# A change to a kernel

A Trainium2 kernel in raw Bass. Each change is traced through the code before it is run; then its result is given, and at the end why.

## The inputs

From the reference program:

~~~python
D_MODEL = 1024
BATCH = 1
SEQ = 256
DEPTH = 1
N_MEM = 256
SC_WIDTH = D_MODEL
SC_KERNEL = 3
CF_WIDTH = D_MODEL
CF_KERNEL = 31
XA_HEADS = 4
XA_HEAD_DIM = D_MODEL // XA_HEADS
PEER_HEADS = 8
PEER_NKEYS = 128
PEER_TOPK = 16
PEER_QDIM = 256
PEER_HALF = PEER_QDIM // 2
PEER_EXPERTS = PEER_NKEYS * PEER_NKEYS
PEER_CHUNK = 128
IN_COLS = 3 * SC_WIDTH + 2 * CF_WIDTH + 2 * D_MODEL
EPS = 1e-6
N_HEADS_A = 8
N_KV_A = 2
HEAD_DIM_A = 64
WINDOW = 128
BLOCK = 128
N_HEADS_B = 8
QK_NOPE = 64
QK_ROPE = 32
V_DIM_B = 64
Q_LORA = 256
KV_LORA = 128
ROPE_THETA = 10000.0
D_FF = 4 * D_MODEL
WIDTH_A = N_HEADS_A * HEAD_DIM_A
WIDTH_B = N_HEADS_B * V_DIM_B
KV_WIDTH_A = N_KV_A * HEAD_DIM_A
Q_HEAD_B = QK_NOPE + QK_ROPE
KV_HEAD_B = QK_NOPE + V_DIM_B
SPLITS = (D_MODEL, D_MODEL, WIDTH_A, KV_WIDTH_A, KV_WIDTH_A, Q_LORA, KV_LORA, QK_ROPE)
D_IN = int(sum(SPLITS))
SPLIT_IDX = tuple(int(i) for i in np.cumsum(SPLITS)[:-1])
_drawn_inputs = setup_inputs
def setup_inputs(seed=0):
    out = dict(first_inputs(seed))
    for name, value in second_inputs(seed + 1).items():
        if name != "x":
            out[name + "_2"] = value
    return out
def setup_inputs(seed=0):
    import zlib
    import numpy as np
    out = dict(_drawn_inputs(seed))
    spreads = {}
    factors = {'cf_b_pw1': 2.769,
     'cf_ln_g': 2.745,
     'cf_ln_b': 2.704,
     'norm_xa_g': 5.932,
     'norm_mem_g': 4.809,
     'q_a_norm_2': 7.439,
     'kv_a_norm_2': 4.657,
     'post_norm_mix_2': 3.743,
     'pre_norm_mlp_2': 12.825,
     'post_norm_mlp_2': 16.539,
     'sinks_2': 5.993}
    for name, (base, spread) in spreads.items():
        noise = np.random.default_rng([zlib.crc32(name.encode()), seed]).standard_normal(out[name].shape)
        drawn = base * np.exp(spread * noise) if base else spread * noise
        out[name] = __import__('jax').numpy.asarray(drawn.astype(out[name].dtype))
    for name, factor in factors.items():
        out[name] = (out[name] * factor).astype(out[name].dtype)
    return out
~~~

## The kernel

This version passes the check below. Parts that the changes do not touch are left out, as marked.

~~~python
from contextlib import ExitStack
import concourse.bass as bass
from concourse import mybir
F32, F32R, BF16 = mybir.dt.float32, mybir.dt.float32r, mybir.dt.bfloat16
I32, U32 = mybir.dt.int32, mybir.dt.uint32
ALU = mybir.AluOpType
ACT = mybir.ActivationFunctionType
AX = mybir.AxisListType.X
P = 128
SEQ = 256
D = 1024
DT = D // P
NC = SEQ // P
EPS = 1e-6
SCK, CFK = 3, 31
XH, XHD = 4, 256
PH, NKEYS, TOPK = 8, 128, 16
HA, HDA, KVA = 8, 64, 2
HB, NOPE, ROPE = 8, 64, 32
QHB, KVHB = NOPE + ROPE, 128
FF = 4096
RING, SLOT = 3, 2048
LEAD = 2
PAIRS = PH // 2
# ... lines 25 to 30 stand in the diff
C2 = 0.0019350051879882812
C3 = TWO_PI - C1 - C2
PI_IN = 3.1415925
HALF_PI = 1.5707963267948966
ROUND = 12582912.0
LOWEST = -3.0e38
# ... lines 37 to 41 left out
VEC_AT, NVEC = {}, 0
# ... lines 43 to 46 left out
CONST_AT, NCONST = {}, 0
# ... lines 48 to 50 left out
def plan():
    p = []
    def add(weight, blocks, name, per, engine, first=0):
        for n, b in enumerate(blocks):
            p.append((weight, b, [(name, first + n * per + j) for j in range(per)], engine))
    def other(name, n, engine, first=0):
        p.append((None, 0, [(name, first + i) for i in range(n)], engine))
# ... lines 58 to 70 left out
    add("w_mix_out", range(4), "mix", 2, "dve")
    add("w_q", range(4), "q", 2, "dve")
    other("xpv", XH, "dve")
    add("w_xo", range(4), "xo", 2, "dve")
    for pair in range(PAIRS):
        add("w_peer_q", [2 * pair, 2 * pair + 1], "pq", 2, "act", 4 * pair)
# ... lines 77 to 83 stand in the diff
    add("w_in_2", [8, 9], "qa", 2, "act")
    p.append(("w_kv_b_2", 0, [("kn", i) for i in range(HB)] + [("vb", i) for i in range(4)], "act"))
    other("krot", 1, "dve")
    p.append(("w_q_b_2", 0, [("qb", i) for i in range(HB)], "act"))
    for i in range(HA + HB + 3):
        if i >= 3:
            other(("apv", "bpv")[(i - 3) // HA], 1, "dve", (i - 3) % HA)
# ... lines 91 to 97 left out
    for half in range(2):
# ... lines 99 to 101 left out
PLAN = plan()
LOADS = [(weight, b) for weight, b, _, _ in PLAN if weight]
LOAD_AT = {key: i for i, key in enumerate(LOADS)}
# ... lines 105 to 107 left out
LOAD_OF = {tile: LOAD_AT[weight, b] for weight, b, tiles, _ in PLAN if weight for tile in tiles}
FREE_ORDER = []
_seen = {"act": 0, "dve": 0}
for _, _, _e in TILES:
    _seen[_e] += 1
    FREE_ORDER.append((_e, _seen[_e]))
BEFORE_GATHERS = LOAD_OF["pq", 15]
BEFORE_ATTENTION = LOAD_OF["ga", 0] + LEAD - 1
# ... lines 116 to 131 stand in the diff
NORMED = {}
_n = 0
for _name, _k in NORMS:
    if _name not in ("ln_mean", "xa", "mlp"):
        _n += _k
        NORMED[_name] = _n
SPLITS = {"h1": (8, 0, 0, None), "mem": (8, 1, 0, None), "sc": (8, 0, 0, ("gcf", 7)), "pw": (8, 1, 0, ("k", 7)),
          "merge": (8, 0, 0, ("sc", 7)), "xa": (8, 1, 0, ("pw", 7)), "o": (8, 0, 0, ("mix", 7)),
# ... lines 140 to 151 left out
def split_count(name, k):
    return SPLIT_ENDS[name] - SPLITS[name][0] + k + 1
UNITS = [("x", h) for h in range(XH)] + [("a", h) for h in range(HA)] + [("b", h) for h in range(HB)]
# ... lines 155 to 157 left out
def two_blocks(nc, T):
    ctx = ExitStack()
    with ctx:
        def sem(name):
            return ctx.enter_context(nc.semaphore(name))
        def sb(name, words, dt=F32):
            return ctx.enter_context(nc.sbuf_tensor(name, [P, words], dt))
        W = DT * SEQ
        CFW, CXW = CFK - 1 + SEQ, SCK - 1 + SEQ
# ... lines 167 to 169 left out
        x_res = sb("x_res", W)
        h_norm = sb("h_norm", W)
        squares = sb("squares", W)
        zeros = sb("zeros", P)
        mean_d = sb("mean_d", P)
        mean_q = sb("mean_q", P)
        mean_kv = sb("mean_kv", P)
        rstd = sb("rstd", SEQ)
# ... lines 178 to 183 stand in the diff
        sin_t = sb("sin_t", SEQ)
        cos_t = sb("cos_t", SEQ)
        turns = sb("turns", SEQ)
        probs = sb("probs", 2 * U2)
        probs_t = squares[:, 0:2 * U2]
        pos_i = probs[:, 0:SEQ].bitcast(I32)
        row_max = sb("row_max", 2 * NC)
        neg_max = sb("neg_max", 2 * NC)
        row_sum = sb("row_sum", 2 * NC)
        sink_e = sb("sink_e", 2 * NC)
# ... lines 194 to 204 left out
        (rows_early, scores, q_peer, cand, top_v, top_i, top_f, fin_v, fin_i, part_i, part_f, pick, expert, gates,
         gsum, stage, pre, gel, weight) = shared(
# ... lines 207 to 210 left out
            ("pre", 2 * TOPK, F32), ("gel", TOPK, F32), ("weight", 2 * TOPK, F32))
        x_hi = [sb("x_hi_a", W, F32R), x_hi_b]
        x_lo = [sb("x_lo_a", W, F32R), x_lo_b]
        (sig, cf_in, cx_in, c_buf, cf_acc, gate_sc, gate_cf) = shared(
            ("sig", W, F32),
            ("cf_in", DT * CFW, F32),
            ("cx_in", DT * CXW, F32),
            ("c_buf", W, F32),
# ... lines 219 to 228 stand in the diff
        late_places += [3 * RING, 3 * RING + 1]
        def expert_rows(k):
            if k < ROWS_EARLY:
                return rows_early[:, k * 2 * D:(k + 1) * 2 * D]
            at = late_places[k - ROWS_EARLY]
            return rows_late[:, at * 2 * D:(at + 1) * 2 * D]
        (gate_a, gate_b, q_a, k_a, v_a, c_q, c_kv, k_r, q_b, k_b, v_b, o_a) = shared(
            ("gate_a", W, F32), ("gate_b", W, F32), ("q_a", 4 * SEQ, F32), ("k_a", KVA * SEQ, F32),
            ("v_a", NC * P, F32), ("c_q", 2 * SEQ, F32), ("c_kv", SEQ, F32), ("k_r", SEQ, F32),
            ("q_b", HB * SEQ, F32), ("k_b", HB * SEQ, F32), ("v_b", NC * D, F32), ("o_a", 4 * SEQ, F32))
        alibi = squares[:, 2 * U2:]
        o_b = q_a
        (hid_hi, hid_lo, hid) = shared(("hid_hi", FH * SEQ, F32R), ("hid_lo", FH * SEQ, F32R), ("hid", 4 * SEQ, F32))
        x_hi.append(hid_hi)
        x_lo.append(hid_lo)
# ... lines 244 to 250 stand in the diff
            at = VEC_AT[name] + i
            return vec[:, at:at + n]
        def k_of(name, lo=0, hi=None):
            at = CONST_AT[name]
            n = dict(CONSTS)[name]
            return const[:, at + lo:at + (n if hi is None else hi)]
        ident = k_of("ident")
        def ct(buf, i, width=SEQ):
            return buf[:, i * width:(i + 1) * width]
        def acc(name, i, width=SEQ):
            return ACC[TILE_AT[name, i] % 4][:, 0:width]
        raw_landed = [sem(f"raw_landed{i}") for i in range(RING)]
        w_hi_ready = sem("w_hi_ready")
        w_lo_ready = {"dve": sem("w_lo_by_dve"), "pool": sem("w_lo_by_pool")}
        x_hi_ready = sem("x_hi_ready")
        x_lo_ready = sem("x_lo_ready")
# ... lines 267 to 274 left out
        filled = sem("filled")
        acc_ready = sem("acc_ready")
# ... lines 277 to 283 left out
        dve_step = sem("dve_step")
# ... lines 285 to 306 left out
        rows_landed = [sem(f"rows_landed{i}") for i in range(TOPK)]
        slot_seen = sem("slot_seen")
        dotted = sem("dotted")
        rows_free = sem("rows_free")
        gelu_done = sem("gelu_done")
# ... lines 312 to 318 stand in the diff
            key = id(s)
            counts[key] = counts.get(key, 0) + n
            return s, counts[key]
        def wait_drained(eng, name, i):
            engine, n = FREE_ORDER[TILE_AT[name, i]]
            eng.wait_ge(acc_freed[engine], n)
        def wait_tile(eng, name, i):
            eng.wait_ge(acc_ready, TILE_AT[name, i] + 1)
# ... lines 327 to 329 left out
        def w_lo_split(eng, api, i):
            eng.wait_ge(w_hi_ready, i + 1)
            if i >= RING:
                eng.wait_ge(acc_ready, LAST_TILE[i - RING] + 1)
            api.tensor_tensor(ring(w_lo, i), ring(raw, i), ring(w_hi, i).bitcast(F32),
                              ALU.subtract).then_inc(w_lo_ready[LO_BY[i][0]], 1)
        block = ctx.enter_context(nc.Block())
        @block.sync
        def _(sp):
            sp.dma_start(x_res[:].rearrange("p (t s) -> p t s", t=DT),
                         T["x_t"].rearrange("(t p) s -> p t s", p=P)).then_inc(x_landed, 16)
            def load(i):
                name, b = LOADS[i]
                if i >= RING:
                    engine, n = LO_BY[i - RING]
                    sp.wait_ge(w_lo_ready[engine], n)
                sp.dma_start(ring(raw, i), T[name][b]).then_inc(raw_landed[i % RING], 16)
            sp.dma_start(vec[:], T["vecs"]).then_inc(vec_landed, 16)
            load(0)
            load(1)
            sp.dma_start(const[:], T["consts"]).then_inc(const_landed, 16)
            sp.dma_start(mem_raw.rearrange("p (t s) -> p t s", t=DT),
                         T["mem_t"].rearrange("(t p) s -> p t s", p=P)).then_inc(mem_landed, 16)
            sp.dma_start(pos_i, T["positions_2"].to_broadcast([P, SEQ])).then_inc(pos_landed, 16)
            sp.dma_start(pos_ci[:], T["positions_col"]).then_inc(pos_landed, 16)
# ... lines 355 to 361 stand in the diff
            for half in range(2):
                tiles = slice(half * DT // 2, (half + 1) * DT // 2)
                sp.wait_ge(residual_added, DT + tiles.stop)
                sp.dma_start(T["out_t"].rearrange("(t p) s -> p t s", p=P)[:, tiles],
                             x_res[:].rearrange("p (t s) -> p t s", t=DT)[:, tiles]).then_inc(out_stored, 16)
            sp.wait_ge(out_stored, 32)
        @block.gpsimd
        def _(pool):
            g = nc.gpsimd
            g.memset(mean_d[:], 1.0 / D).then_inc(filled, 1)
            g.memset(mean_q[:], 1.0 / 256).then_inc(filled, 1)
            g.memset(mean_kv[:], 1.0 / 128).then_inc(filled, 1)
# ... lines 374 to 379 stand in the diff
                while n_lo[0] <= min(last, len(LOADS) - 1):
                    if LO_BY[n_lo[0]][0] == "pool":
                        w_lo_split(pool, g, n_lo[0])
                    n_lo[0] += 1
            subtract_to(BEFORE_GATHERS)
            def gathers(head, stage_at, first=False):
                if not first:
                    g.tensor_copy(stage_at, expert[:, bass.ds(head * TOPK, TOPK)]).then_inc(staged, 1)
                    pool.wait_ge(staged, head)
                for k in range(TOPK):
                    if first:
# ... lines 391 to 394 left out
                        elif k >= ROWS_EARLY + RING and (k - ROWS_EARLY - RING) % 2 == 0:
                            step = min((k - ROWS_EARLY - RING) // 2, RING - 1)
                            pool.wait_ge(acc_ready, LAST_TILE[BEFORE_GATHERS - RING + 1 + step] + 1)
                    else:
                        pool.wait_ge(rows_free, head * TOPK + (k + 1 - TOPK + DIAGS))
                        pool.sem_inc(slot_seen, 1)
                    g.indirect_dma_start(out=expert_rows(k), out_offset=None, in_=T["peer_uv"],
                                         in_offset=bass.IndirectOffsetOnAxis(ap=stage_at[:, k:k + 1], axis=0),
                                         ).then_inc(rows_landed[k], 16)
            pool.wait_ge(experts_known, 1)
            gathers(0, expert, first=True)
            gathers(1, stages[1])
            with pool.Fori(1, NC * PAIRS) as p:
# ... lines 408 to 414 stand in the diff
                _, h = UNITS[u]
                subtract_to(BEFORE_ATTENTION + (u - XH) // 2)
                if u >= XH + 2:
                    pool.wait_ge(s_front, u - 1)
                g.tensor_scalar(ct(alibi, u % 2, U2), dist[:], -float(2.0 ** (-(h + 1.0) * 8.0 / HA)), None,
                                ALU.mult).then_inc(alibi_scaled, 1)
# ... lines 421 to 424 left out
        def _(pe):
            tile = [0]
            def open_tile(name, i):
                t = tile[0]
                assert TILE_AT[name, i] == t, (name, i, t)
                if t >= 4:
                    engine, n = FREE_ORDER[t - 4]
                    pe.wait_ge(acc_freed[engine], n)
                tile[0] += 1
                return ACC[t % 4]
# ... lines 435 to 439 left out
            def halves(x, k, cols=slice(0, SEQ)):
                _, pair, first, _ = SPLITS[x]
                pe.wait_ge(x_lo_ready, split_count(x, k))
# ... lines 443 to 448 left out
            def linear(name, which, wname, b, x, kt, cols, lo=0, rows=P, first_k=0, after=None):
                w = slot(wname, b)
                for j, i in enumerate(which):
                    out = open_tile(name, i)
                    for k in range(kt):
                        at = k * cols + lo + j * P
                        mm = three(out[0:rows, 0:SEQ], [half[:, at:at + rows] for half in w],
# ... lines 456 to 462 left out
            def stat(name, ready, src=squares, ones=mean_d, only=None):
                n = NORM_AT[name]
                kt = NORMS[n][1]
                for k in range(kt) if only is None else only:
# ... lines 467 to 471 left out
                    mm = nc.tensor.matmul(STAT[:, 0:SEQ], ones[:], ct(src, k), start=(k == 0), stop=(k == kt - 1))
                    if k == kt - 1:
                        mm.then_inc(stat_ready, 1)
            def stat_sq(name, ones=mean_d, only=None):
                stat(name, lambda k: pe.wait_ge(squared, square_count(name, k)), squares, ones, only)
# ... lines 477 to 483 left out
            def attention(units, beside=lambda i: None):
                units = list(units)
                for i in range(len(units) + 3):
                    if i < len(units):
# ... lines 488 to 493 left out
                        for c in range(NC):
                            out, q = ct(SCORE[u % 2], c), slice(c * P, (c + 1) * P)
                            if kind == "x":
                                for k in range(2):
                                    mm = nc.tensor.matmul(out, ct(q_x, 2 * h + k)[:, q], ct(k_mem, 2 * h + k),
                                                          start=(k == 0), stop=(k == 1))
                            elif kind == "a":
                                r = slice(HDA * (h % 2), HDA * (h % 2) + HDA)
                                mm = nc.tensor.matmul(out, ct(q_a, h // 2)[r, q], ct(k_a, h // 4)[r, :],
                                                      start=True, stop=True)
                            else:
                                mm = nc.tensor.matmul(out, ct(q_b, h)[0:QHB, q], ct(k_b, h)[0:QHB, :],
                                                      start=True, stop=True)
                        mm.then_inc(s_ready, 1)
                    if 2 <= i < len(units) + 2:
# ... lines 509 to 512 left out
                        for m in range(2):
                            for c in range(NC):
                                mm = nc.tensor.transpose(ct(TRANS[u % 2], m * NC + c, P),
                                                         ct(probs, u % 2, U2)[:, c * SEQ + m * P:c * SEQ + (m + 1) * P], ident)
                        mm.then_inc(pt_ready, 1)
                    if i >= 3:
# ... lines 519 to 531 left out
                        for dst, values, row, at, width in parts:
                            for m in range(2):
                                mm = nc.tensor.matmul(dst, values[:, m * row + at:m * row + at + width], ct(pt, m),
# ... lines 535 to 550 left out
            for b in range(4):
                w = slot("w_kv", 4 + b)
                for c in range(NC):
                    out = open_tile("v", NC * b + c)
                    for k in range(DT):
                        mm = three(out[:, 0:256], halves("mem", k, slice(c * P, (c + 1) * P)),
# ... lines 557 to 571 left out
            for pair in range(PAIRS):
# ... lines 573 to 576 left out
                wait_drained(pe, "pq", 4 * pair + 3)
                for c in range(NC):
                    out = open_tile("score", NC * pair + c)
                    for j in range(4):
                        mm = nc.tensor.matmul(out[:, j * P:(j + 1) * P], ct(q_peer, (4 * pair + j) % 8)[:, c * P:(c + 1) * P],
                                              subkeys[:, (j % 2) * NKEYS:(j % 2 + 1) * NKEYS], start=True, stop=True)
                    mm.then_inc(acc_ready, 1)
                for n in range(4 if pair == 0 else 0):
                    c, half = divmod(n, 2)
                    out = open_tile("htok", n)
                    for j in range(4):
                        mm = nc.tensor.transpose(out[:, j * P:(j + 1) * P],
                                                 ct(h_norm, 4 * half + j)[:, c * P:(c + 1) * P], ident)
                    mm.then_inc(acc_ready, 1)
            def bracket(c, start):
                for half in range(2):
# ... lines 593 to 628 stand in the diff
                out = open_tile("va", c)
                for k in range(DT):
                    mm = three(out[:, 0:P], halves("h2", k, slice(c * P, (c + 1) * P)),
                               [half[:, k * 256 + P:(k + 1) * 256] for half in w], k == 0, k == DT - 1)
                mm.then_inc(acc_ready, 1)
            linear("ckv", range(1), "w_in_2_tail", 0, "h2", DT, P + ROPE)
            linear("kr", range(1), "w_in_2_tail", 0, "h2", DT, P + ROPE, lo=P, rows=ROPE)
            linear("cq", range(2), "w_in_2", 11, "h2", DT, 256)
# ... lines 637 to 641 left out
            for h in range(HB):
                out = open_tile("kn", h)
                three(out[0:NOPE, 0:SEQ], [half[:, h * KVHB:h * KVHB + NOPE] for half in w], halves("kv", 0),
                      True, True).then_inc(acc_ready, 1)
            for c in range(NC):
                for part in range(2):
                    out = open_tile("vb", 2 * c + part)
                    three(out[:, :], halves("kv", 0, slice(c * P, (c + 1) * P)),
                          [half[:, part * 512:(part + 1) * 512] for half in w], True, True).then_inc(acc_ready, 1)
# ... lines 651 to 653 left out
            nc.tensor.matmul(out[0:QHB, 0:SEQ], rot, k_r[NOPE:QHB, :], start=True, stop=True).then_inc(acc_ready, 1)
            w = slot("w_q_b_2", 0)
            for h in range(HB):
                out = open_tile("qb", h)
                for k in range(2):
                    at = k * HB * QHB + h * QHB
                    mm = three(out[0:QHB, 0:SEQ], [half[:, at:at + QHB] for half in w], halves("q", k), k == 0, k == 1)
# ... lines 661 to 688 left out
        def _(act):
            s = nc.scalar
            def square(name, ready, src):
                for k in range(dict(NORMS)[name]):
                    square_tile(name, k, ready, src)
# ... lines 694 to 698 left out
            def split_hi(x, k, ready, src, **scale):
                _, pair, first, reader = SPLITS[x]
# ... lines 701 to 704 left out
            def split_all(x, ready, src, at=0):
                for k in range(SPLITS[x][0]):
                    split_hi(x, k, ready, ct(src, at + k))
            n_hi = [0]
            def ahead(name, i):
                if (name, i) in LOAD_OF:
                    at = LOAD_OF[name, i]
                    round_to(min(at + LEAD, BEFORE_GATHERS) if at <= BEFORE_GATHERS else at + LEAD)
            def round_to(last):
                while n_hi[0] <= min(last, len(LOADS) - 1):
                    i = n_hi[0]
                    act.wait_ge(raw_landed[i % RING], 16 * (i // RING + 1))
                    if i >= RING:
                        act.wait_ge(acc_ready, LAST_TILE[i - RING] + 1)
                    s.activation(ring(w_hi, i), ring(raw, i), ACT.Copy).then_inc(w_hi_ready, 1)
                    n_hi[0] += 1
            def normed_tile(norm_name):
                first = NORMED[norm_name] - dict(NORMS)[norm_name]
                return lambda k: act.wait_ge(normed, first + k + 1)
            def drained_tile(name, of=lambda k: k):
                return lambda k: wait_drained(act, name, of(k))
            def root(name):
                act.wait_ge(stat_ready, NORM_AT[name] + 1)
                n = ROOTS.index(name)
                if n:
                    if ROOTS[n - 1] in SCALED:
                        wait_drained(act, {"xa": "q", "mlp": "up"}[ROOTS[n - 1]], 0)
                    else:
                        act.wait_ge(normed, NORMED[ROOTS[n - 1]])
                s.activation(root_buf[:], STAT[:, 0:SEQ], ACT.Sqrt, bias=eps[:, 0:1]).then_inc(rooted, 1)
            def drain(name, i, out, func=ACT.Copy, width=SEQ, bias=None, rows=slice(0, P)):
# ... lines 736 to 738 left out
                s.activation(out, acc(name, i, width)[rows, :], func, **more).then_inc(acc_freed["act"], 1)
            def softmax(units, beside=lambda i: None):
                units = list(units)
                for i in range(len(units) + 1):
                    if i < len(units):
# ... lines 744 to 748 left out
                        for c in range(NC):
                            at = NC * (u % 2) + c
# ... lines 751 to 755 left out
                            s.activation(p_c, src, ACT.Exp, bias=neg_max[:, at:at + 1], scale=scale,
                                         accum_out=row_sum[:, at:at + 1]).then_inc(s_exp, 1)
                            if kind == "a":
                                s.activation(sink_e[:, at:at + 1], v("sinks_2", h), ACT.Exp,
                                             bias=neg_max[:, at:at + 1]).then_inc(s_sink, 1)
                    beside(i)
                    if i >= 1:
                        u = units[i - 1]
                        act.wait_ge(pt_ready, u + 1)
                        if u >= 2 and u - 2 >= units[0]:
                            kind2, h2 = UNITS[u - 2]
                            wait_tile(act, PV_TILES[kind2], h2)
# ... lines 768 to 774 stand in the diff
            round_to(1)
            for b in range(4):
                for i in range(2 * b, 2 * b + 2):
                    drain("g", i, ct(sig, i), ACT.Sigmoid, bias=v("cf_b_pw1", 8 + i))
                ahead("a", 2 * b)
                if b == 0:
                    act.wait_ge(mem_landed, 16)
                    square("mem", lambda k: None, mem_raw)
# ... lines 783 to 785 left out
                    split_all("mem", normed_tile("mem"), mem_raw)
# ... lines 787 to 798 left out
            for b in range(4):
                for c in range(NC):
                    i = NC * b + c
                    drain("v", i, v_mem[:, c * D + b * 256:c * D + (b + 1) * 256], width=256)
                    split_hi("sc", i, drained_tile("b"), ct(c_buf, i))
# ... lines 804 to 811 left out
                normed_tile("ln_var")(i)
# ... lines 813 to 822 left out
            for i in range(8):
                ahead("mix", i)
                square_tile("xa", i, drained_tile("mix"), x_res)
# ... lines 826 to 830 left out
            split_all("o", drained_tile("xpv", lambda k: k // 2), o_x)
            for i in range(8):
                ahead("xo", i)
                square_tile("peer", i, drained_tile("xo"), x_res)
            root("peer")
            split_all("peer", normed_tile("peer"), h_norm)
            def exp_gates(p):
                act.wait_ge(gates_in, p + 1)
                at = gates[:, bass.ds(p * K2, K2)]
                s.activation(at, at, ACT.Exp).then_inc(gates_exp, 1)
            for pair in range(PAIRS):
                for i in range(4 * pair, 4 * pair + 4):
                    drain("pq", i, ct(q_peer, i % 8))
                for c in range(NC):
                    drain("score", NC * pair + c, ct(scores, c * PAIRS + pair, 512), width=512)
                for i in range(4 if pair == 0 else 0):
# ... lines 847 to 875 stand in the diff
                for half in range(2):
                    ins = s.activation(ct(k_a, kv)[half * HDA:(half + 1) * HDA, :],
                                       acc("ka", 0)[kv * HDA:(kv + 1) * HDA, :], ACT.Copy)
                    if kv == KVA - 1 and half == 1:
                        ins.then_inc(acc_freed["act"], 1)
# ... lines 881 to 884 left out
            s.activation(k_r[NOPE:QHB, :], acc("kr", 0)[0:ROPE, :], ACT.Copy).then_inc(acc_freed["act"], 1)
            square("kv_a", drained_tile("ckv"), c_kv)
# ... lines 887 to 889 left out
            square("q_a", drained_tile("cq"), c_q)
            split_all("kv", normed_tile("kv_a"), c_kv)
            for i in range(2):
                drain("qa", i, ct(q_a, i))
            root("q_a")
            split_all("q", normed_tile("q_a"), c_q)
            for i in range(2, 4):
                drain("qa", i, ct(q_a, i))
            for h in range(HB):
                ahead("kn", h)
                wait_tile(act, "kn", h)
                s.activation(ct(k_b, h)[0:NOPE, :], acc("kn", h)[0:NOPE, :], ACT.Copy).then_inc(acc_freed["act"], 1)
# ... lines 902 to 921 left out
            for name, gate in (("ga", gate_a), ("gb", gate_b)):
                wait_drained(act, name, DT - 1)
                for half in range(2):
                    at = ct(gate, half, 4 * SEQ)
# ... lines 926 to 934 left out
                square_tile("post_mix", i, drained_tile("wo"), h_norm)
# ... lines 936 to 939 left out
                square_tile("mlp", i, lambda k: None, x_res)
# ... lines 941 to 950 left out
                        square_tile("post_mlp", i, drained_tile("down", lambda k: 8 + k), h_norm)
            root("post_mlp")
        @block.vector
        def _(dve):
            w_ = nc.vector
            def link(ins, s=None):
                dve.wait_ge(*done(ins, dve_step if s is None else s))
# ... lines 958 to 960 left out
            def norm(name, src, gain, dst, by=None):
                rstd_of(name, by)
                for i in range(NORMS[NORM_AT[name]][1]):
                    tok = done(w_.scalar_tensor_tensor(out=ct(dst, i), in0=ct(src, i), scalar=v(gain, i),
                                                       in1=rstd[:] if by is None else by,
                                                       op0=ALU.mult, op1=ALU.mult), normed)
                dve.wait_ge(*tok)
            def split_lo(x, k, src, gain=None):
                _, pair, first, reader = SPLITS[x]
# ... lines 970 to 973 left out
                if gain is None:
                    ins = w_.tensor_tensor(out, src, hi, ALU.subtract)
                else:
                    ins = w_.scalar_tensor_tensor(out=out, in0=src, scalar=v(gain, k), in1=hi,
                                                  op0=ALU.mult, op1=ALU.subtract)
                ins.then_inc(x_lo_ready, 1)
            def split_all(x, src):
                for k in range(SPLITS[x][0]):
                    split_lo(x, k, ct(src, k))
            def norm_split(name, src, gain, dst, x):
                rstd_of(name)
                k = NORMS[NORM_AT[name]][1]
                for i in range(k + 1):
                    if i < k:
                        done(w_.scalar_tensor_tensor(out=ct(dst, i), in0=ct(src, i), scalar=v(gain, i),
                                                     in1=rstd[:], op0=ALU.mult, op1=ALU.mult), normed)
                    if i:
                        split_lo(x, i - 1, ct(dst, i - 1))
# ... lines 992 to 996 left out
            def subtract_to(last):
                while n_lo[0] <= min(last, len(LOADS) - 1):
                    if LO_BY[n_lo[0]][0] == "dve":
                        w_lo_split(dve, w_, n_lo[0])
                    n_lo[0] += 1
            def freed(ins):
                return done(ins, acc_freed["dve"])
# ... lines 1004 to 1045 left out
            def conformer_taps():
                for pair in range(4):
                    last = {}
                    for k in range(CFK):
                        for i in (2 * pair, 2 * pair + 1):
# ... lines 1051 to 1055 left out
                            else:
                                dve.wait_ge(*last[i])
                                ins = w_.scalar_tensor_tensor(out=ct(cf_acc, i) if k == CFK - 1 else sums, in0=src,
# ... lines 1059 to 1205 left out
            def top16(rows, step):
# ... lines 1207 to 1211 left out
                last = [None] * len(rows)
# ... lines 1213 to 1231 left out
            def choose(p):
# ... lines 1233 to 1261 left out
                w_.tensor_copy(expert[:, bass.ds(p * K2, K2)], part_f[:]).then_inc(experts_known, 1)
                fv = fin_v[:].rearrange("p (h k) -> p h k", h=2)
                gp = gates[:, bass.ds(p * K2, K2)].rearrange("p (h k) -> p h k", h=2)
                w_.tensor_tensor(gp, fv, fv[:, :, 0:1].to_broadcast([P, 2, TOPK]), ALU.subtract).then_inc(gates_in, 1)
# ... lines 1266 to 1280 left out
            for i in range(0, 8, 2):
                ahead("pq", i)
            wait_drained(dve, "score", 0)
            for _ in choose(0):
                pass
# ... lines 1286 to 1338 stand in the diff
            norm_split("kv_a", c_kv, "kv_a_norm_2", c_kv, "kv")
            ahead("qa", 0)
            norm_split("q_a", c_q, "q_a_norm_2", c_q, "q")
            ahead("qa", 2)
            ahead("kn", 0)
            def rotate(name, i, raw_rows):
                wait_tile(dve, name, i)
                link(w_.tensor_tensor(turns[r, :], acc(name, i)[r, :], sin_t[r, :], ALU.mult))
                link(w_.tensor_tensor(raw_rows, raw_rows, cos_t[r, :], ALU.mult))
                dve.wait_ge(*freed(w_.tensor_tensor(raw_rows, raw_rows, turns[r, :], ALU.add)))
# ... lines 1349 to 1381 left out
            def post_norm(name, gain, scaled_for=None):
                rstd_of(name)
                for i in range(DT + 1):
                    if i < DT:
                        tok = done(w_.scalar_tensor_tensor(out=ct(h_norm, i), in0=ct(h_norm, i), scalar=v(gain, i),
# ... lines 1387 to 1393 left out
                    last = tok
# ... lines 1395 to 1437 left out
    half = ROPE // 2
# ... lines 1439 to 1476 left out
    arrays["w_in_2"] = host_tiles(one["w_in_2"][:, :whole], 256)
# ... lines 1478 to 1485 left out
~~~

## The check

Each version is built for the chip and then run in the instruction-level simulator with its race detector on. The run must end, and the outputs must be finite and agree with the reference within bounds. A version can fail by a data race, a semaphore race, a deadlock, NaN or inf, wrong values, a read of memory that it has not written, or a refusal by the build. The simulator fills memory that was never written with NaN and refuses most reads of bytes that still belong to an earlier tile.

## Change 1, to the kernel above

~~~diff
--- before.py
+++ after.py
@@ -25,6 +25,7 @@
 ROWS_EARLY, ROWS_LATE = 5, 11
 GROUP = 4
 DIAGS = 8
+LAST_GROUPS = ((0, 4), (4, 8), (8, 12), (12, 14), (14, 15), (15, 16))
 FH = FF // P // 2
 TWO_PI = 6.283185307179586
 C1 = 6.28125
@@ -77,7 +78,6 @@
         other("score", NC, "act", NC * pair)
         if pair == 0:
             other("htok", 4, "act")
-    other("yt", 4, "dve")
     p.append(("w_in_2", 10, [("ka", 0), ("va", 0), ("va", 1)], "act"))
     p.append(("w_in_2_tail", 0, [("ckv", 0), ("kr", 0)], "act"))
     add("w_in_2", [11], "cq", 2, "act")
@@ -116,16 +116,16 @@
 DVE_BUSY = ([("w_in", b) for b in (*range(12), *range(20, 28))]
             + [("w_kv", b) for b in range(4, 8)] + [("cf_w_pw2", b) for b in range(2)]
             + [("w_peer_q", b) for b in range(2, 6)]
-            + [("w_in_2", b) for b in range(2, 8)])
-LATE_QUERIES = range(LOAD_OF["pq", 12], BEFORE_GATHERS + 1)
+            + [("w_in_2", b) for b in (2, 3, 4, 5, 6, 7, 11)])
+BY_DVE = range(LOAD_OF["pq", 12], BEFORE_GATHERS + 3)
 LO_BY = []
 _seen = {"dve": 0, "pool": 0}
 for _i in range(len(LOADS)):
-    _e = "pool" if _i % 3 == 2 and _i not in LATE_QUERIES or LOADS[_i] in DVE_BUSY else "dve"
+    _e = "pool" if _i % 3 == 2 and _i not in BY_DVE or LOADS[_i] in DVE_BUSY else "dve"
     _seen[_e] += 1
     LO_BY.append((_e, _seen[_e]))
-NORMS = [("mix", 8), ("mem", 8), ("ln_mean", 8), ("ln_var", 8), ("xa", 8), ("peer", 8), ("final", 8),
-         ("mix2", 8), ("kv_a", 1), ("q_a", 2), ("post_mix", 8), ("mlp", 8), ("post_mlp", 8)]
+NORMS = [("mix", 8), ("mem", 8), ("ln_mean", 8), ("ln_var", 8), ("xa", 8), ("peer", 8),
+         ("kv_a", 1), ("q_a", 2), ("post_mix", 8), ("mlp", 8), ("post_mlp", 8)]
 SQUARES = [(name, k) for name, k in NORMS if name != "ln_mean"]
 ROOTS = [name for name, _ in NORMS if name != "ln_mean"]
 NORM_AT = {name: i for i, (name, _) in enumerate(NORMS)}
@@ -178,6 +178,9 @@
         root_buf = sb("root_buf", SEQ)
         eps = sb("eps", 1)
         pos_row = sb("pos_row", SEQ)
+        eps_squared = sb("eps_squared", 1)
+        gain_h = sb("gain_h", DT)
+        gain_square = sb("gain_square", DT)
         pos_ci = sb("pos_ci", NC, I32)
         pos_col = sb("pos_col", NC)
         dist = sb("dist", NC * SEQ)
@@ -219,10 +222,20 @@
             ("cf_acc", W, F32), ("gate_sc", W, F32), ("gate_cf", W, F32))
         k_mem, v_mem, q_x, o_x, mem_raw = cf_in[:, 0:W], cx_in[:, 0:NC * D], c_buf, sig, cf_acc
         h_tok = squares
-        y_tok, diag = h_norm[:, 0:D], h_norm[:, D:D + DIAGS * P]
+        square_gains, diag = h_norm[:, 0:D], h_norm[:, D:D + DIAGS * P]
         onehot = probs[:].bitcast(BF16)[:, 0:2 * TOPK * TOPK]
         top_work = [turns, root_buf]
         stages = [stage[:, i * TOPK:(i + 1) * TOPK] for i in range(2)]
+        def x_half(c, half):
+            return x_res[:].rearrange("p (t s) -> p t s", t=DT)[:, 4 * half:4 * half + 4, c * P:(c + 1) * P]
+        def x_piece(c, k):
+            return x_res[:, k * SEQ + c * P:k * SEQ + (c + 1) * P]
+        def h_piece(c, k):
+            return squares[:, c * D + k * P:c * D + (k + 1) * P]
+        def h_tile(k):
+            return squares[:].rearrange("p (c t s) -> p t c s", c=NC, t=DT)[:, k]
+        def by_chunk(tile):
+            return tile.rearrange("p (c s) -> p c s", c=NC)
         late_places = list(range(RING))
         for load in range(BEFORE_GATHERS - RING + 1, BEFORE_GATHERS + 1):
             late_places += [RING + load % RING, 2 * RING + load % RING]
@@ -244,7 +257,8 @@
         psum = [ctx.enter_context(nc.psum_tensor(f"bank{i}", [P, 512], F32)) for i in range(8)]
         ACC = psum[0:4]
         STAT, SCORE, TRANS = psum[4], psum[5:7], (psum[7], psum[4])
-        Y_ACC = [psum[5:7], (psum[7], psum[4])]
+        Y_ACC = [psum[5:7], (psum[4], psum[7])]
+        H_STAT, X_STAT = psum[5], psum[6]
         TAP_ACC = psum[5:7]
         SHORT_ACC, RSTD_PS = psum[7][:, 0:SEQ], psum[7][:, SEQ:2 * SEQ]
         def v(name, i=0, n=1):
@@ -312,7 +326,13 @@
         weight_ready = sem("weight_ready")
         diag_ready = sem("diag_ready")
         y_ready = sem("y_ready")
-        y_copied = sem("y_copied")
+        y_added = sem("y_added")
+        x_squared = sem("x_squared")
+        gains_spread = sem("gains_spread")
+        x_stat = sem("x_stat")
+        x_rooted = sem("x_rooted")
+        h_ready = sem("h_ready")
+        residual_scaled = sem("residual_scaled")
         counts = {}
         def done(ins, s, n=1):
             ins.then_inc(s, n)
@@ -355,7 +375,6 @@
             sp.dma_start(subkeys[:].rearrange("p (a n) -> p a n", a=2), T["subkeys_t"].rearrange("a c n -> c a n")).then_inc(subkeys_landed, 16)
             for i in range(2, BEFORE_GATHERS + 1):
                 load(i)
-            sp.wait_ge(dotted, NC * PH * TOPK)
             sp.wait_ge(rows_free, NC * PH * TOPK - TOPK + DIAGS + ROWS_EARLY + RING)
             for i in range(BEFORE_GATHERS + 1, len(LOADS)):
                 load(i)
@@ -374,6 +393,7 @@
             g.memset(zeros[:], 0.0).then_inc(filled, 1)
             g.memset(cf_in[:].rearrange("p (t s) -> p t s", t=DT)[:, :, 0:CFK - 1], 0.0).then_inc(filled, 1)
             g.memset(cx_in[:].rearrange("p (t s) -> p t s", t=DT)[:, :, 0:SCK - 1], 0.0).then_inc(filled, 1)
+            g.memset(eps_squared[:], EPS * EPS).then_inc(filled, 1)
             g.memset(eps[:], EPS).then_inc(filled, 1)
             n_lo = [0]
             def subtract_to(last):
@@ -408,7 +428,7 @@
                 pool.wait_ge(experts_known, p + 1)
                 gathers(p * 2, stages[0])
                 gathers(p * 2 + 1, stages[1])
-            pool.wait_ge(y_ready, NC)
+            pool.wait_ge(x_lo_ready, split_count("h2", DT - 1))
             subtract_to(BEFORE_ATTENTION)
             wait_tile(pool, "ka", 0)
             for u in range(XH, XH + HA):
@@ -593,36 +613,40 @@
                     mm = nc.tensor.matmul(Y_ACC[c][half][:, :], zeros[:], const[:, 0:512],
                                           start=start, stop=not start)
                 return mm
-            def add_rows(c, j):
+            def add_rows(c, j, last=False):
                 for k in range(TOPK):
                     pe.wait_ge(diag_ready, j * TOPK + (k + 1))
-                    for half in range(2):
-                        mm = nc.tensor.matmul(Y_ACC[c][half][:, :], ct(diag, k % DIAGS, P),
-                                              expert_rows(k)[:, D + half * 512:D + (half + 1) * 512],
-                                              start=False, stop=False)
-                    mm.then_inc(rows_free, 1)
-            def y_to_channels(c):
-                pe.wait_ge(y_copied, 2 * c + 2)
-                for half in range(2):
-                    out = open_tile("yt", 2 * c + half)
-                    for j in range(4):
-                        at = (4 * half + j) * P
-                        mm = nc.tensor.transpose(out[:, j * P:(j + 1) * P], y_tok[:, at:at + P], ident)
-                    mm.then_inc(acc_ready, 1)
+                    for t in range(DT):
+                        mm = nc.tensor.matmul(ct(Y_ACC[c][t // 4], t % 4, P),
+                                              expert_rows(k)[:, D + t * P:D + (t + 1) * P], ct(diag, k % DIAGS, P),
+                                              start=False, stop=last and k == TOPK - 1 and t % 4 == 3)
+                        if last and k == TOPK - 1 and t == DT // 2 - 1:
+                            mm.then_inc(y_ready, 1)
+                    mm.then_inc(y_ready if last and k == TOPK - 1 else rows_free, 1)
+            def x_stats(c):
+                pe.wait_ge(gains_spread, DT)
+                for k in range(DT):
+                    pe.wait_ge(x_squared, 2 * c + 1 + k // 4)
+                    mm = nc.tensor.matmul(H_STAT[:, 0:P], ct(square_gains, k, P), h_piece(c, k),
+                                          start=(k == 0), stop=(k == DT - 1))
+                mm.then_inc(x_stat, 1)
+                for k in range(DT):
+                    mm = nc.tensor.matmul(X_STAT[:, 0:P], mean_d[:], h_piece(c, k), start=(k == 0), stop=(k == DT - 1))
+                mm.then_inc(x_stat, 1)
             pe.sem_inc(rows_free, DIAGS)
             bracket(0, True)
             with pe.Fori(0, PH) as j:
                 add_rows(0, j)
-            bracket(0, False).then_inc(y_ready, 1)
+            bracket(0, False).then_inc(y_ready, 2)
             bracket(1, True)
             add_rows(1, PH)
-            y_to_channels(0)
-            with pe.Fori(PH + 1, 2 * PH) as j:
+            add_rows(1, PH + 1)
+            x_stats(0)
+            with pe.Fori(PH + 2, 2 * PH - 1) as j:
                 add_rows(1, j)
-            bracket(1, False).then_inc(y_ready, 1)
-            y_to_channels(1)
-            stat_sq("final")
-            stat_sq("mix2")
+            add_rows(1, 2 * PH - 1, last=True)
+            pe.wait_ge(x_rooted, 2)
+            x_stats(1)
             linear("ka", range(1), "w_in_2", 10, "h2", DT, 256)
             w = slot("w_in_2", 10)
             for c in range(NC):
@@ -768,7 +792,7 @@
                         s.activation(ct(probs_t, u % 2, U2), TRANS[u % 2][:, :], ACT.Copy).then_inc(pt_copied, 1)
             act.wait_ge(x_landed, 16)
             square("mix", lambda k: None, x_res)
-            act.wait_ge(filled, 7)
+            act.wait_ge(filled, 8)
             round_to(0)
             root("mix")
             split_all("h1", normed_tile("mix"), h_norm)
@@ -847,29 +871,54 @@
                     drain("htok", i, h_tok[:, i * 512:(i + 1) * 512], width=512)
                 if pair == PAIRS - 2:
                     exp_gates(0)
-            def head(g_, side):
-                for q in range(TOPK // GROUP):
-                    at = side * TOPK + q * GROUP
-                    act.wait_ge(dotted, g_ * TOPK + (q + 1) * GROUP)
-                    s.activation(gel[:, q * GROUP:(q + 1) * GROUP], pre[:, at:at + GROUP], ACT.Gelu).then_inc(gelu_done, 1)
+            def head(g_, side, groups=None):
+                for q, (lo, hi) in enumerate(groups or [(at, at + GROUP) for at in range(0, TOPK, GROUP)]):
+                    act.wait_ge(dotted, g_ * TOPK + hi)
+                    s.activation(gel[:, lo:hi], pre[:, side * TOPK + lo:side * TOPK + hi], ACT.Gelu).then_inc(gelu_done, 1)
                     act.wait_ge(weight_ready, g_ * (TOPK // GROUP) + (q + 1))
-                    for k in range(q * GROUP, (q + 1) * GROUP):
+                    for k in range(lo, hi):
                         act.wait_ge(rows_free, g_ * TOPK + (k + 1))
                         s.activation(ct(diag, k % DIAGS, P), ident, ACT.Copy,
                                      scale=weight[:, side * TOPK + k:side * TOPK + k + 1]).then_inc(diag_ready, 1)
-            with act.Fori(0, NC * PAIRS - 1) as p:
+                    if groups and q in (2, 3):
+                        act.wait_ge(rows_free, g_ * TOPK + DIAGS + ROWS_EARLY + RING + 2 * (q - 2) + 1)
+                        round_to(BEFORE_GATHERS + q - 1)
+            def square_x(c):
+                for half in range(2):
+                    act.wait_ge(y_added, 2 * c + half + 1)
+                    s.activation(squares[:, c * D + half * 512:c * D + (half + 1) * 512].rearrange("p (t s) -> p t s", t=4),
+                                 x_half(c, half), ACT.Square).then_inc(x_squared, 1)
+            def root_of_h(c):
+                act.wait_ge(x_stat, 2 * c + 1)
+                if c:
+                    act.wait_ge(residual_scaled, DT)
+                s.activation(pos_row[:, 0:P], H_STAT[:, 0:P], ACT.Sqrt, bias=eps_squared[:, 0:1]).then_inc(x_rooted, 1)
+            def root_of_x(c):
+                act.wait_ge(x_stat, 2 * c + 2)
+                s.activation(pos_row[:, P:2 * P], X_STAT[:, 0:P], ACT.Sqrt, bias=eps[:, 0:1]).then_inc(x_rooted, 1)
+            with act.Fori(0, PAIRS) as p:
+                head(p * 2, 0)
+                exp_gates(p + 1)
+                head(p * 2 + 1, 1)
+            head(PH, 0)
+            exp_gates(PAIRS + 1)
+            square_x(0)
+            head(PH + 1, 1)
+            root_of_h(0)
+            root_of_x(0)
+            with act.Fori(PAIRS + 1, NC * PAIRS - 1) as p:
                 head(p * 2, 0)
                 exp_gates(p + 1)
                 head(p * 2 + 1, 1)
             head(NC * PH - 2, 0)
-            head(NC * PH - 1, 1)
-            square("final", drained_tile("yt", lambda k: 2 + k // 4), x_res)
-            root("final")
-            act.wait_ge(y_ready, NC)
-            round_to(BEFORE_GATHERS + 2)
-            square("mix2", normed_tile("final"), x_res)
-            root("mix2")
-            split_all("h2", normed_tile("mix2"), h_norm)
+            head(NC * PH - 1, 1, LAST_GROUPS)
+            s.activation(sink_e[:, 0:1], eps[:, 0:1], ACT.Sqrt)
+            square_x(1)
+            root_of_h(1)
+            for k in range(DT):
+                act.wait_ge(h_ready, DT + k + 1)
+                s.activation(by_chunk(ct(x_hi[0], k)), h_tile(k), ACT.Copy).then_inc(x_hi_ready, 1)
+            root_of_x(1)
             ahead("ka", 0)
             wait_tile(act, "ka", 0)
             for kv in range(KVA):
@@ -1286,53 +1335,93 @@
             for i in range(8, 16, 2):
                 ahead("pq", i)
             wait_drained(dve, "htok", 3)
-            def products(g_, c, side, pieces=()):
+            def products(g_, c, side, pieces=(), last=False):
                 pieces = iter(pieces)
-                def weigh(q):
-                    at = side * TOPK + q * GROUP
+                def weigh(q, lo, hi):
                     dve.wait_ge(gelu_done, g_ * (TOPK // GROUP) + (q + 1))
-                    w_.tensor_tensor(weight[:, at:at + GROUP], gel[:, q * GROUP:(q + 1) * GROUP],
-                                     gates[:, bass.ds(g_ * TOPK + q * GROUP, GROUP)], ALU.mult).then_inc(weight_ready, 1)
+                    w_.tensor_tensor(weight[:, side * TOPK + lo:side * TOPK + hi], gel[:, lo:hi],
+                                     gates[:, bass.ds(g_ * TOPK + lo, hi - lo)], ALU.mult).then_inc(weight_ready, 1)
                 for k in range(TOPK):
                     dve.wait_ge(rows_landed[k], g_ * 16 + 16)
                     row = expert_rows(k)[:, 0:D]
                     w_.scalar_tensor_tensor(out=row, in0=row, scalar=1.0, in1=h_tok[:, c * D:(c + 1) * D],
                                             op0=ALU.mult, op1=ALU.mult,
                                             accum_out=pre[:, side * TOPK + k:side * TOPK + k + 1]).then_inc(dotted, 1)
+                    if last:
+                        for q, (lo, hi) in enumerate(LAST_GROUPS):
+                            if k == hi - 1:
+                                weigh(q, lo, hi)
+                                if q == 3:
+                                    dve.wait_ge(rows_free, g_ * TOPK + DIAGS + ROWS_EARLY + RING + 2)
+                                    subtract_to(BEFORE_GATHERS + 1)
+                        continue
                     if k >= 3 and k % 2:
                         next(pieces, None)
                     if k >= GROUP and k % GROUP == 1:
-                        weigh(k // GROUP - 1)
+                        weigh(k // GROUP - 1, k // GROUP * GROUP - GROUP, k // GROUP * GROUP)
                 for _ in pieces:
                     pass
-                weigh(TOPK // GROUP - 1)
+                if not last:
+                    weigh(TOPK // GROUP - 1, TOPK - GROUP, TOPK)
             def take_y(c):
-                dve.wait_ge(y_ready, c + 1)
                 for half in range(2):
-                    w_.tensor_copy(y_tok[:, half * 512:(half + 1) * 512], Y_ACC[c][half][:, :]).then_inc(y_copied, 1)
-                for half in range(2):
-                    wait_tile(dve, "yt", 2 * c + half)
-                    xs = x_res[:].rearrange("p (t s) -> p t s", t=DT)[:, 4 * half:4 * half + 4, c * P:(c + 1) * P]
-                    tok = freed(w_.tensor_tensor(xs, acc("yt", 2 * c + half, 512).rearrange("p (t s) -> p t s", t=4),
-                                                 xs, ALU.add))
+                    dve.wait_ge(y_ready, 2 * c + half + 1)
+                    tok = done(w_.tensor_tensor(x_half(c, half), Y_ACC[c][half][:, :].rearrange("p (t s) -> p t s", t=4),
+                                                x_half(c, half), ALU.add), y_added)
                 dve.wait_ge(*tok)
+            def spread_gains():
+                final, mix = v("final_norm_g", 0, DT), v("pre_norm_mix_2", 0, DT)
+                link(w_.tensor_tensor(gain_h[:], final, mix, ALU.mult))
+                link(w_.tensor_tensor(gain_square[:], final, final, ALU.mult))
+                link(w_.tensor_scalar(gain_square[:], gain_square[:], EPS, 1.0 / D, ALU.add, ALU.mult))
+                for k in range(DT):
+                    w_.tensor_scalar(ct(square_gains, k, P), zeros[:], gain_square[:, k:k + 1], None,
+                                     ALU.add).then_inc(gains_spread, 1)
+            def h_of(c, k):
+                w_.scalar_tensor_tensor(out=h_piece(c, k), in0=x_piece(c, k), scalar=gain_h[:, k:k + 1],
+                                        in1=rstd[:, 0:P], op0=ALU.mult, op1=ALU.mult).then_inc(h_ready, 1)
+            def scale_residual(c):
+                for k in range(DT):
+                    tok = done(w_.scalar_tensor_tensor(out=x_piece(c, k), in0=x_piece(c, k), scalar=v("final_norm_g", k),
+                                                       in1=rstd[:, P:2 * P], op0=ALU.mult, op1=ALU.mult), residual_scaled)
+                return tok
+            def norm_first_chunk():
+                dve.wait_ge(x_rooted, 2)
+                link(w_.reciprocal(rstd[:], pos_row[:]))
+                for k in range(DT):
+                    h_of(0, k)
+                dve.wait_ge(h_ready, DT)
+                scale_residual(0)
             def pair(p, c):
                 products(p * 2, c, 0, choose_next(p))
                 products(p * 2 + 1, c, 1)
             pair(0, 0)
             with dve.Fori(1, PAIRS) as p:
                 pair(p, 0)
+            spread_gains()
             products(PH, 1, 0, choose_next(PAIRS))
             take_y(0)
             products(PH + 1, 1, 1)
-            with dve.Fori(PAIRS + 1, NC * PAIRS - 1) as p:
+            pair(PAIRS + 1, 1)
+            norm_first_chunk()
+            with dve.Fori(PAIRS + 2, NC * PAIRS - 1) as p:
                 pair(p, 1)
             products(NC * PH - 2, 1, 0, finish(NC * PAIRS - 1))
-            products(NC * PH - 1, 1, 1)
+            products(NC * PH - 1, 1, 1, last=True)
             take_y(1)
-            norm("final", x_res, "final_norm_g", x_res)
-            subtract_to(BEFORE_GATHERS + 1)
-            norm_split("mix2", x_res, "pre_norm_mix_2", h_norm, "h2")
+            subtract_to(BEFORE_GATHERS + 2)
+            dve.wait_ge(x_rooted, 3)
+            link(w_.reciprocal(rstd[:, 0:P], pos_row[:, 0:P]))
+            h_of(1, 0)
+            for k in range(DT):
+                if k + 1 < DT:
+                    h_of(1, k + 1)
+                dve.wait_ge(x_hi_ready, split_count("h2", k))
+                w_.tensor_tensor(by_chunk(ct(x_lo[0], k)), h_tile(k), by_chunk(ct(x_hi[0], k).bitcast(F32)),
+                                 ALU.subtract).then_inc(x_lo_ready, 1)
+            dve.wait_ge(x_rooted, 4)
+            link(w_.reciprocal(rstd[:, P:2 * P], pos_row[:, P:2 * P]))
+            dve.wait_ge(*scale_residual(1))
             ahead("ka", 0)
             ahead("ckv", 0)
             ahead("cq", 0)
~~~

### Trace

1. The diff, hunk by hunk.
   - `LAST_GROUPS`: uneven groups for head 15.
   - Plan: "yt" tiles go.
   - `BY_DVE`: the lo split of loads BG+1 and BG+2 (BG is `BEFORE_GATHERS`) moves to DVE, and block 11 to Pool.
   - `NORMS`: "final" and "mix2" go.
   - Buffers: `eps_squared`, `gain_h` and `gain_square` are new, `square_gains` takes h_norm[:, 0:D], and `h_piece` is a view of `squares`.
   - PSUM: `Y_ACC[1]` becomes banks 4 and 7. `H_STAT` is bank 5 and `X_STAT` bank 6.
   - Semaphores: seven replace `y_copied`.
   - SP drops its `dotted` wait. Pool adds a memset and waits on `x_lo_ready` instead of `y_ready`.
   - PE: transposed `add_rows`, and `x_stats`. ACT: `square_x`, `root_of_h`, `root_of_x`. DVE: `take_y`, `spread_gains`, `h_of`, `scale_residual`.

2. `filled`: seven memsets are printed before the change (three means, zeros, cf_in, cx_in, eps). An eighth is added and ACT waits for 8. The count matches. The new tensors hold 17 words per partition.

3. SP without `dotted`: can a load overwrite a row that DVE still reads? SP waits for 256 - 16 + 8 + 5 + 3 = 256. PE gives 8 first, so 248 rows are done, which is head 15 with k = 0..7. Raw slots hold k = 5, 6, 7. Each row's matmul waits on `diag_ready`, the diagonal waits on `weight_ready`, and that follows the group's `dotted`. The removed wait is implied for these rows.

4. The last head's early splits.
   - ACT, q=2: 240 + 8 + 8 + 0 + 1 = 257, so rows 0..8 are done. k=8 lies in the w_hi slot of load BG-2, the same slot as BG+1, which `round_to(BEFORE_GATHERS + 1)` fills.
   - ACT, q=3: 259, rows 0..10. k=10 lies in the w_hi slot of BG-1, the slot of BG+2.
   - DVE, q=3: 258, rows 0..9. k=9 is the w_lo slot for BG+1.
   - Can these waits lock? Diagonals 8..11 are issued before ACT waits for row 8, and DVE's wait needs only row 9. ACT has rounded BG+1 before the q=3 gelu. No cycle appears.
   - BG+2's w_lo (k=11) is written after `take_y(1)`, so after `y_ready` reaches 4.

5. `y_ready` and `rows_free`. `bracket(0, False).then_inc(y_ready, 2)` gives 2. The last row gives 3 at t=3 and 4 at t=7. `take_y(1)` waits 3 for bank 4 and 4 for bank 7, so DVE reads bank 4 while PE finishes in bank 7, a different bank. `rows_free` ends at 8 + 255 = 263, and the largest printed wait is 259.

6. `add_rows` shapes: lhsT is a row slice [token, 128 channels] and rhs is the diagonal [token, token], so the output is [channel, token] in 128 columns at `t % 4`. `bracket(c, True)` clears and sets the whole bank through zeros, so writes with `start=False` accumulate, as the Trainium skill's PSUM page states for has_written bits. `x_half` has the matching layout (t, s).

7. `x_stats(0)` uses banks 5 and 6, which held `Y_ACC[0]`. Is DVE's read over? k=0 waits for `x_squared` 1, which follows `y_added` 1, DVE's read of bank 5. k=4 waits for 2, which covers bank 6 before `X_STAT`. `square_x(0)` overwrites h_tok's first half only after `y_added`, which DVE raises after chunk 0's products. Ordered.

8. Chunk 0's reuse of `squares`. `x_stats(0)` reads h_piece(0, k) twice: the `H_STAT` pass (`x_stat` 1), then the `X_STAT` pass (`x_stat` 2). `norm_first_chunk` does `dve.wait_ge(x_rooted, 2)`; the second increment comes from `root_of_x(0)`, which waits for `x_stat` 2. Both passes are over before `h_of(0, k)` writes h_piece(0, k).

9. Chunk 1's reuse, with the same question. PE enters with `x_stat` at 2 and `x_rooted` at 2. Its eight `H_STAT` matmuls read h_piece(1, 0..7) and the eighth raises `x_stat` to 3. Then eight more matmuls, `nc.tensor.matmul(X_STAT[:, 0:P], mean_d[:], h_piece(c, k), ...)`, read the same h_piece(1, 0..7), and the last raises `x_stat` to 4.
   - ACT: `root_of_h(1)` waits for `x_stat` 3 and `residual_scaled` 8, the latter raised long before by chunk 0. It raises `x_rooted` to 3.
   - DVE: `dve.wait_ge(x_rooted, 3)`, the reciprocal, then `h_of(1, 0)`, whose output is `out=h_piece(c, k)`, squares[:, 1024:1152]. `h_of(1, 1)` follows at once.
   - So DVE writes h_piece(1, 0) knowing only that the first pass finished. The `X_STAT` matmul k=0 reads those bytes in the second pass.

10. Does another line order that pair? Only `x_stat` 4 marks the end of the second pass. It is awaited by `root_of_x(1)`, which ACT reaches after copying all of x_hi, and that copy waits for `h_ready` 9..16, raised by these very `h_of` writes. DVE's own wait for `x_rooted` 4 stands after the whole h loop. `y_ready`, `y_added` and `x_squared` all precede the second pass. The link after the reciprocal is DVE's own. Matmuls run in program order on PE, but DVE is another queue, and the Trainium skill says engines synchronize only through semaphores. The write-after-read pair is unordered for every k.

11. Remaining places.
    - `pos_row[:, 0:P]` is rewritten by `root_of_h(1)` after `residual_scaled` 8, past DVE's reciprocal.
    - The second `H_STAT` start follows `x_rooted` 2, so ACT's reads of banks 5 and 6 are over.
    - x_lo waits for x_hi per tile, and each x_hi tile waits for `h_ready` 8 + k + 1, covering both chunks.
    - Alibi lies in squares' second half; Pool waits for the last `x_lo_ready` of h2 first.
    - `exp_gates` covers 1..4, 5, then 6 and 7.
    - Whether SPLITS's h2 entry uses pair 0 is in left-out lines.

12. Weighing: build, counts and banks close, and no cycle was found. The one fault is step 10's: DVE overwrites squared chunk 1 while PE may still read it for the mean of x squared. The access pair lacks an order on every schedule, so a race detector should report it whatever the timing. Altered values would be a consequence met later. The forecast is a data race on `squares` between `h_of(1, k)` and the `X_STAT` matmuls.

Verdict before the run: it fails with a data race (chance of passing: 4 in 100).

### Result

The version failed with a data race.

~~~text
RaceCondition: Single-core race (core 0)
WRITE(squares) without proper synchronization with prior op READ(squares) which is PE instruction #5295, but this WRITE is only synchronized with PE instructions through #5294.
Prior Instruction I-6286 :  PE Matmult out=[dt.float32@bank6_set:[[512, 128], [1, 128]]] in=[dt.float32@squares_set+1024:[[2048, 128], [1, 128]], dt.float32@mean_d_set:[[128, 128], [1, 128]]] start_tensor_calc=True stop_tensor_calc=False tile_size=(128, 128) tile_position=(0, 0) 
Current Instruction I-14745 : DVE TensorScalarPtr wait:S[dve_step]>=300 out=[dt.float32@squares_set+1024:[[2048, 128], [1, 128]]] in=[dt.float32@x_res_set+128:[[2048, 128], [1, 128]], dt.float32@gain_h_set:[[8, 128], [1, 1]], dt.float32@rstd_set:[[256, 128], [1, 128]]] op0=AluOpType.mult reverse0=False op1=AluOpType.mult reverse1=False apply_transpose=False is_tensor_scalar_addr=False is_scalar_tensor_tensor=True is_tensor_tensor_scan=False negate_second_output=False  update:S[h_ready]++1
~~~

## Trying a fix

Step 9 of the trace found this fault. PE #5295 is the `X_STAT` matmul k=0 reading `squares` +1024 into bank 6; DVE's write is `h_of(1, 0)`, ordered only through #5294, the last `H_STAT` matmul. A repair must make DVE wait for `x_stat` 4, already raised after the second pass.

~~~diff
--- before.py
+++ after.py
@@ -1412,4 +1412,5 @@
             subtract_to(BEFORE_GATHERS + 2)
             dve.wait_ge(x_rooted, 3)
+            dve.wait_ge(x_stat, 4)
             link(w_.reciprocal(rstd[:, 0:P], pos_row[:, 0:P]))
             h_of(1, 0)
~~~

The eighth `X_STAT` matmul raises `x_stat` to 4, so the wait puts every read of h_piece(1, k) before the first `h_of(1, k)`. PE reaches that count needing only `x_rooted` 2, `gains_spread` and `x_squared`, none of which depends on these writes, so no cycle appears. No count or space changes. The risk is a second fault hidden until now, perhaps in left-out lines such as the h2 entry of `SPLITS` or the reuse of buffers after the gathers. Chance of passing: 85 in 100.

The patched version passed the check.

The run confirms the added wait; the patched version was not run on a chip. The patch cures the fault. The forecast's "every read of h_piece(1, k)" is too wide: PE's reads are covered, but ACT and DVE read these pieces later through `h_tile(k)`. Its "must" is too strict: a wait for `x_stat` 4 is one repair, and a result buffer apart from the squares would also remove this pair. Chunk 1's `h_of` writes lose their overlap with the `X_STAT` pass. The reciprocal, which does not touch `squares`, waits too; the wait could stand after it.

## Why change 1 failed

The deciding rule is from the Trainium skill's architecture overview: engines run in parallel and synchronize only through semaphores. Before the change these bytes had no such writer: "mix2" took its squares from `squares` and `norm_split` wrote its result to `h_norm`. A chip has the same missing order, so `X_STAT` could be summed over overwritten data; whether the timing would hit it was not run.

The trace in hindsight. The forecast of a data race on `squares` was right, and steps 9 and 10 decided it; both hold.

One statement of step 1 is too wide. Under `_i % 3 == 2` at most one of the neighbouring loads BG+1 and BG+2 was Pool's before, so at most one of the two moved to DVE; the other was DVE's already. Whether block 11, load BG+3, was Pool's before by the same test rests on left-out lines. Nothing later rests on either point. Recounted and holding: 17 new words, the SP wait of 256, the row waits 257, 258 and 259, `rows_free` ending at 263, and `h_ready` 9 to 16.

Step 11 left the pair of the h2 entry in `SPLITS` open because those lines are left out. The patched version passed, so that doubt and the cycle question of step 4 raise no complaint in the simulator. The trace named no second fault, and the run showed none.

To carry over. When a buffer feeds two passes of matmuls and is then overwritten in place, check that the writer's wait descends from the last pass that reads it; a wait on the first pass's result proves nothing about the second. Where an earlier chunk is handled with a later semaphore value, as `x_rooted` 2 was here, compare the two chunks' waits.
